# Final expert's last down-projection weight load split into two transfers, with filler matmuls before the last down-projection pieces

A Trainium2 kernel in raw Bass, reviewed for correctness before it was run.

## The reference

~~~python
import math
import jax, jax.numpy as jnp
from jax import lax
import numpy as np
D_MODEL = 1024
BATCH = 1
SEQ = 256
DEPTH = 1
N_META = 16
S5_GROUP = 16
S5_GROUPS = 32
S5_WIDTH = S5_GROUP * S5_GROUPS
S5_STATE = 64
DT_MIN = 0.001
DT_MAX = 0.1
HG_HEADS = 4
HG_HEAD_DIM = 128
HG_WIDTH = HG_HEADS * HG_HEAD_DIM
CHUNK = 64
N_BRANCH = 2
IN_WIDTH = S5_WIDTH + 4 * HG_WIDTH + N_BRANCH * D_MODEL
IN_SPLITS = (S5_WIDTH, S5_WIDTH + HG_WIDTH, S5_WIDTH + 2 * HG_WIDTH,
             S5_WIDTH + 3 * HG_WIDTH, S5_WIDTH + 4 * HG_WIDTH)
N_EXPERTS = 32
TOP_K = 4
D_EXPERT = D_MODEL
SWIGLU_ALPHA = 1.702
SWIGLU_LIMIT = 7.0
MOE_BLOCK = 256
EPS = 1e-6
kernel_name = "hybrid_s5_hgrn2_moe_meta"
def rmsnorm(x, gain):
    x32 = x.astype(jnp.float32)
    y = x32 * lax.rsqrt(jnp.mean(x32 * x32, axis=-1, keepdims=True) + EPS)
    return (y * gain.astype(jnp.float32)).astype(x.dtype)
def s5_mixer(u, lam_re, lam_im, log_dt, b_re, b_im, c_re, c_im, d_skip, w_glu):
    f32 = jnp.float32
    bsz, seq_len, _ = u.shape
    u32 = u.astype(f32).reshape(bsz, seq_len, S5_GROUPS, S5_GROUP)
    lam = lax.complex(lam_re.astype(f32), lam_im.astype(f32))
    dt = jnp.exp(log_dt.astype(f32))[:, None]
    lam_bar = jnp.exp(lam * dt)
    b_mat = lax.complex(b_re.astype(f32), b_im.astype(f32))
    b_bar = ((lam_bar - 1.0) / lam)[:, :, None] * b_mat
    bu = jnp.einsum('gph,blgh->blgp', b_bar, u32.astype(jnp.complex64))
    a = jnp.broadcast_to(lam_bar, bu.shape)
    def combine(left, right):
        a_l, b_l = left
        a_r, b_r = right
        return a_r * a_l, a_r * b_l + b_r
    _, states = lax.associative_scan(combine, (a, bu), axis=1)
    c_mat = lax.complex(c_re.astype(f32), c_im.astype(f32))
    y = jnp.real(jnp.einsum('ghp,blgp->blgh', c_mat, states)) + d_skip.astype(f32) * u32
    y = jax.nn.gelu(y.reshape(bsz, seq_len, S5_WIDTH))
    return y * jax.nn.sigmoid(y @ w_glu.astype(f32))
def hgrn2_mixer(q, fpre, v, g, lb, gn_gain):
    f32 = jnp.float32
    bsz, seq_len, _ = q.shape
    f = lb + (1.0 - lb) * jax.nn.sigmoid(fpre.astype(f32))
    logf = jnp.log(f)
    k = 1.0 - f
    q = jax.nn.silu(q.astype(f32))
    v = v.astype(f32)
    pad = CHUNK - N_META
    def to_chunks(t):
        t = jnp.pad(t, ((0, 0), (pad, 0), (0, 0)))
        n_chunks = t.shape[1] // CHUNK
        t = t.reshape(bsz, n_chunks, CHUNK, HG_HEADS, HG_HEAD_DIM)
        return t.transpose(1, 0, 3, 2, 4)
    qc, kc, vc, lc = to_chunks(q), to_chunks(k), to_chunks(v), to_chunks(logf)
    bc = jnp.cumsum(lc, axis=3)
    causal = jnp.tril(jnp.ones((CHUNK, CHUNK), dtype=bool))[:, :, None]
    def step(state, inp):
        qi, ki, vi, bi = inp
        diff = bi[:, :, :, None, :] - bi[:, :, None, :, :]
        decay = jnp.exp(jnp.where(causal, diff, -jnp.inf))
        scores = jnp.einsum('bhid,bhjd,bhijd->bhij', qi, ki, decay)
        o = scores @ vi + jnp.einsum('bhid,bhde->bhie', qi * jnp.exp(bi), state)
        b_last = bi[:, :, -1:, :]
        state = (jnp.exp(b_last[:, :, 0, :, None]) * state
                 + jnp.einsum('bhjd,bhje->bhde', ki * jnp.exp(b_last - bi), vi))
        return state, o
    s0 = jnp.zeros((bsz, HG_HEADS, HG_HEAD_DIM, HG_HEAD_DIM), f32)
    _, o = lax.scan(step, s0, (qc, kc, vc, bc))
    o = o.transpose(1, 0, 3, 2, 4).reshape(bsz, -1, HG_HEADS, HG_HEAD_DIM)[:, pad:]
    o = o * lax.rsqrt(jnp.mean(o * o, axis=-1, keepdims=True) + EPS)
    o = o.reshape(bsz, seq_len, HG_WIDTH) * gn_gain.astype(f32)
    return o * jax.nn.silu(g.astype(f32))
def moe(xn, w_router, b_router, w_gate_up, b_gate_up, w_down, b_down):
    f32 = jnp.float32
    bsz, seq_len, d = xn.shape
    tokens = xn.reshape(-1, d)
    n_tok = tokens.shape[0]
    logits = (tokens @ w_router + b_router).astype(f32)
    top_logits, top_idx = lax.top_k(logits, TOP_K)
    top_w = jax.nn.softmax(top_logits, axis=-1)
    n_assign = n_tok * TOP_K
    flat_e = top_idx.reshape(-1).astype(jnp.int32)
    flat_tok = jnp.repeat(jnp.arange(n_tok, dtype=jnp.int32), TOP_K)
    flat_w = top_w.reshape(-1)
    order = jnp.argsort(flat_e)
    sorted_e = flat_e[order]
    counts = jnp.bincount(flat_e, length=N_EXPERTS).astype(jnp.int32)
    padded = (counts + MOE_BLOCK - 1) // MOE_BLOCK * MOE_BLOCK
    padded_end = jnp.cumsum(padded)
    padded_start = padded_end - padded
    start = jnp.cumsum(counts) - counts
    rank = jnp.arange(n_assign, dtype=jnp.int32) - start[sorted_e]
    dest = padded_start[sorted_e] + rank
    n_blocks = -(-n_assign // MOE_BLOCK) + N_EXPERTS
    n_rows = n_blocks * MOE_BLOCK
    row_tok = jnp.full((n_rows,), n_tok, dtype=jnp.int32).at[dest].set(flat_tok[order])
    row_w = jnp.zeros((n_rows,), f32).at[dest].set(flat_w[order])
    block_start = jnp.arange(n_blocks, dtype=jnp.int32) * MOE_BLOCK
    block_e = jnp.minimum(jnp.searchsorted(padded_end, block_start, side='right'), N_EXPERTS - 1)
    tokens_pad = jnp.concatenate([tokens, jnp.zeros((1, d), tokens.dtype)], axis=0)
    x_rows = tokens_pad[row_tok].reshape(n_blocks, MOE_BLOCK, d)
    def expert_block(args):
        xb, e = args
        gu = xb @ w_gate_up[e] + b_gate_up[e]
        gate = jnp.minimum(gu[:, ::2], SWIGLU_LIMIT)
        up = jnp.clip(gu[:, 1::2], -SWIGLU_LIMIT, SWIGLU_LIMIT)
        glu = gate * jax.nn.sigmoid(gate * SWIGLU_ALPHA)
        return ((up + 1.0) * glu) @ w_down[e] + b_down[e]
    y_rows = lax.map(expert_block, (x_rows, block_e)).reshape(n_rows, d)
    y = jax.ops.segment_sum(y_rows * row_w[:, None].astype(y_rows.dtype), row_tok,
                            num_segments=n_tok + 1)[:n_tok]
    return y.reshape(bsz, seq_len, d).astype(xn.dtype)
def setup_inputs(seed: int = 0) -> dict:
    key = jax.random.key(seed)
    ks = jax.random.split(key, 32)
    f32 = jnp.float32
    nrm = lambda k, shape, scale: jax.random.normal(k, shape, f32) * scale
    L_ = DEPTH
    x = jax.random.normal(ks[0], (BATCH, SEQ, D_MODEL), f32)
    meta_tokens = nrm(ks[1], (N_META, D_MODEL), 1.0)
    norm1_gain = 1.0 + nrm(ks[2], (L_, D_MODEL), 0.02)
    w_in = nrm(ks[3], (L_, D_MODEL, IN_WIDTH), D_MODEL ** -0.5)
    s5_lambda_re = -0.5 * jnp.exp(nrm(ks[4], (L_, S5_GROUPS, S5_STATE), 0.01))
    s5_lambda_im = (jnp.pi * jnp.arange(S5_STATE, dtype=f32))[None, None, :] + nrm(ks[5], (L_, S5_GROUPS, S5_STATE), 0.01)
    s5_log_dt = jax.random.uniform(ks[6], (L_, S5_GROUPS), f32, math.log(DT_MIN), math.log(DT_MAX))
    s5_b_re = nrm(ks[7], (L_, S5_GROUPS, S5_STATE, S5_GROUP), (2 * S5_GROUP) ** -0.5)
    s5_b_im = nrm(ks[8], (L_, S5_GROUPS, S5_STATE, S5_GROUP), (2 * S5_GROUP) ** -0.5)
    s5_c_re = nrm(ks[9], (L_, S5_GROUPS, S5_GROUP, S5_STATE), (2 * S5_STATE) ** -0.5)
    s5_c_im = nrm(ks[10], (L_, S5_GROUPS, S5_GROUP, S5_STATE), (2 * S5_STATE) ** -0.5)
    s5_d = nrm(ks[11], (L_, S5_GROUPS, S5_GROUP), 1.0)
    s5_w_glu = nrm(ks[12], (L_, S5_WIDTH, S5_WIDTH), S5_WIDTH ** -0.5)
    hgrn_lb_logits = nrm(ks[13], (L_ + 1, HG_WIDTH), 0.1)
    hgrn_norm_gain = 1.0 + nrm(ks[14], (L_, HG_WIDTH), 0.02)
    w_branch_s5 = nrm(ks[15], (L_, S5_WIDTH, D_MODEL), S5_WIDTH ** -0.5)
    w_branch_hgrn = nrm(ks[16], (L_, HG_WIDTH, D_MODEL), HG_WIDTH ** -0.5)
    w_out = nrm(ks[17], (L_, D_MODEL, D_MODEL), D_MODEL ** -0.5)
    norm2_gain = 1.0 + nrm(ks[18], (L_, D_MODEL), 0.02)
    w_router = nrm(ks[19], (L_, D_MODEL, N_EXPERTS), D_MODEL ** -0.5)
    b_router = nrm(ks[20], (L_, N_EXPERTS), 0.01)
    w_gate_up = nrm(ks[21], (L_, N_EXPERTS, D_MODEL, 2 * D_EXPERT), D_MODEL ** -0.5)
    b_gate_up = nrm(ks[22], (L_, N_EXPERTS, 2 * D_EXPERT), 0.01)
    w_down = nrm(ks[23], (L_, N_EXPERTS, D_EXPERT, D_MODEL), D_EXPERT ** -0.5)
    b_down = nrm(ks[24], (L_, N_EXPERTS, D_MODEL), 0.01)
    final_norm_gain = 1.0 + nrm(ks[25], (D_MODEL,), 0.02)
    return {"x": x, "meta_tokens": meta_tokens, "norm1_gain": norm1_gain, "w_in": w_in,
            "s5_lambda_re": s5_lambda_re, "s5_lambda_im": s5_lambda_im, "s5_log_dt": s5_log_dt,
            "s5_b_re": s5_b_re, "s5_b_im": s5_b_im, "s5_c_re": s5_c_re, "s5_c_im": s5_c_im,
            "s5_d": s5_d, "s5_w_glu": s5_w_glu, "hgrn_lb_logits": hgrn_lb_logits,
            "hgrn_norm_gain": hgrn_norm_gain, "w_branch_s5": w_branch_s5, "w_branch_hgrn": w_branch_hgrn,
            "w_out": w_out, "norm2_gain": norm2_gain, "w_router": w_router, "b_router": b_router,
            "w_gate_up": w_gate_up, "b_gate_up": b_gate_up, "w_down": w_down, "b_down": b_down,
            "final_norm_gain": final_norm_gain}
def reference(x, meta_tokens, norm1_gain, w_in, s5_lambda_re, s5_lambda_im, s5_log_dt,
              s5_b_re, s5_b_im, s5_c_re, s5_c_im, s5_d, s5_w_glu, hgrn_lb_logits,
              hgrn_norm_gain, w_branch_s5, w_branch_hgrn, w_out, norm2_gain, w_router, b_router,
              w_gate_up, b_gate_up, w_down, b_down, final_norm_gain):
    f32 = jnp.float32
    bsz = x.shape[0]
    meta = jnp.broadcast_to(meta_tokens[None].astype(x.dtype), (bsz, N_META, D_MODEL))
    h = jnp.concatenate([meta, x], axis=1)
    lower_bounds = jnp.cumsum(jax.nn.softmax(hgrn_lb_logits.astype(f32), axis=0), axis=0)
    for l in range(DEPTH):
        xn = rmsnorm(h, norm1_gain[l])
        proj = xn @ w_in[l]
        u, q, fpre, v, og, gates = jnp.split(proj, IN_SPLITS, axis=-1)
        y_s5 = s5_mixer(u, s5_lambda_re[l], s5_lambda_im[l], s5_log_dt[l], s5_b_re[l], s5_b_im[l],
                        s5_c_re[l], s5_c_im[l], s5_d[l], s5_w_glu[l])
        y_hg = hgrn2_mixer(q, fpre, v, og, lower_bounds[l], hgrn_norm_gain[l])
        gate_s5, gate_hg = jnp.split(jax.nn.sigmoid(gates.astype(f32)), N_BRANCH, axis=-1)
        merged = (gate_s5 * (y_s5 @ w_branch_s5[l].astype(f32))
                  + gate_hg * (y_hg @ w_branch_hgrn[l].astype(f32)))
        h = h + merged.astype(h.dtype) @ w_out[l]
        h = h + moe(rmsnorm(h, norm2_gain[l]), w_router[l], b_router[l], w_gate_up[l],
                    b_gate_up[l], w_down[l], b_down[l])
    y = rmsnorm(h, final_norm_gain)[:, N_META:]
    return y
_drawn_inputs = setup_inputs
def setup_inputs(seed=0):
    import zlib
    import numpy as np
    out = dict(_drawn_inputs(seed))
    spreads = {}
    factors = {'s5_lambda_re': 200.0,
     'hgrn_lb_logits': 3.065,
     'hgrn_norm_gain': 2.841,
     'b_gate_up': 8.0,
     'b_down': 8.0,
     'final_norm_gain': 21.922,
     's5_lambda_im': 27.776,
     's5_log_dt': 31.496,
     's5_b_re': 34.928,
     's5_b_im': 52.752,
     's5_c_re': 27.056,
     's5_c_im': 25.032}
    for name, (base, spread) in spreads.items():
        noise = np.random.default_rng([zlib.crc32(name.encode()), seed]).standard_normal(out[name].shape)
        drawn = base * np.exp(spread * noise) if base else spread * noise
        out[name] = __import__('jax').numpy.asarray(drawn.astype(out[name].dtype))
    for name, factor in factors.items():
        out[name] = (out[name] * factor).astype(out[name].dtype)
    return out
~~~

## The kernel before

This version passed the check below.

Parts that the change does not touch are left out, as marked.

~~~python
from contextlib import ExitStack
import numpy as np
import concourse.bass as bass
from concourse import mybir
F32 = mybir.dt.float32
I32 = mybir.dt.int32
U32 = mybir.dt.uint32
BF16 = mybir.dt.bfloat16
ALU = mybir.AluOpType
ACT = mybir.ActivationFunctionType
AX = mybir.AxisListType.X
P = 128
META, SEQ = 16, 256
TOK = META + SEQ
D = 1024
KD = D // P
W5 = 512
KW = W5 // P
HEADS = 4
STATES = 32 * 64
ST = STATES // P
TT = SEQ // P
E = 32
TOPK = 4
SLOTS = 64
EXTRA = 20
ITEMS = E + EXTRA
UP, DOWN = 4, 2
PIECES = UP + DOWN
PC = 4096
PLACES = 10
HEAD, ROUND = 2, 5
HOME = [4, 5, 2, 3, 8, 9, 6, 7, 0, 1]
RING = 8
EPS = 1e-6
LIMIT = 7.0
LEVELS = [64, 32, 16, 8, 4, 2, 1]
MAGIC = 1.5 * 2.0 ** 23
TWO_PI = 6.2831850
GELU_C = 2 * 0.7978845608028654
C_ID, C_TRI, C_MASK = 0, P, 2 * P
C_T = C_MASK + len(LEVELS) * 64
C_IE = C_T + TOK
C_IS = C_IE + E
C_GC = C_IS + SLOTS
C_GB = C_GC + 4
C_PI = C_GB + 2
C_SEL = C_PI + 1
C_ALL = C_SEL + META
# ... lines 50 to 69 left out
def build(nc, a, out):
    with ExitStack() as ctx:
        def sb(name, shape, dt=F32):
            return ctx.enter_context(nc.sbuf_tensor(name, shape, dt))
        def sem(name):
            return ctx.enter_context(nc.semaphore(name))
        ringf = sb("ring", [P, RING * PC])
        cst = sb("cst", [P, C_ALL])
        x = sb("x", [P, TT, D])
# ... lines 79 to 88 left out
        def at(t, lo, *dims):
            n = int(np.prod(dims))
            v = t[:, lo:lo + n]
            if len(dims) == 1:
                return v
            names = "abcd"[:len(dims)]
            return v.rearrange("p (%s) -> p %s" % (" ".join(names), " ".join(names)),
                               **{k: d for k, d in zip(names, dims)})
        gatesf, w_mix = mixed[:, 0:2 * KD * SEQ], mixed[:, 2 * KD * SEQ:14336]
        gates = gatesf.rearrange("p (a b) -> p a b", a=2 * KD)
        BEYOND = 6144
        def home(place, n=1):
            if HOME[place] < RING:
                return ringf[:, HOME[place] * PC:(HOME[place] + n) * PC]
            lo = BEYOND + (HOME[place] - RING) * PC
            return mixed[:, lo:lo + n * PC]
        prow = early[0:24, 0:P]
        grow1 = early[0:8, P:2 * P]
        grow = early[0:2, 2 * P:6 * P]
        SPLIT = 3 * E
# ... lines 109 to 114 left out
        iota_s = cst[:, C_IS:C_IS + SLOTS]
        L0 = 6 * PC
        xnT = at(ringf, L0, KD, TOK)
        uT = at(ringf, L0 + 2176, KW, TOK)
        v_m = ringf[0:META, L0 + 3264:L0 + 3264 + W5]
        L1 = 7 * PC
        v_a = at(ringf, L1, TT, W5)
        ogT = at(ringf, L1 + 1024, KW, SEQ)
        blk = at(ringf, L1 + 2048, 4, 4, P)
        win = [at(ringf, s * 4096, KD, 512) for s in range(2)]
        qT = at(ringf, 2 * PC, KW, SEQ)
        kT = at(ringf, 2 * PC + 1024, KW, TOK)
        bT = at(ringf, 2 * PC + 2112, KW, TOK)
        xmn = ringf[0:META, 2 * PC:2 * PC + D]
        xm = ringf[0:META, 2 * PC + 1024:2 * PC + 1024 + D]
        s5r = at(ringf[0:ST], 2 * PC + 2112, 8, P)
        s5w = at(ringf, 2 * PC + 3136, 9, ST)
        B0 = 3 * PC
        NT = TOK
        work = [at(ringf, B0 + i * NT, NT) for i in range(17)]
# ... lines 135 to 166 left out
        kc = at(ringf, M0 + 10768, 1024)
        dec = [at(ringf, M0 + 4672, 1024), at(ringf, 2 * PC + 3072, 1024)]
        tmpl = at(rout, 512, 8, 64)
        khTm = rout[0:META, 0:W5]
# ... lines 171 to 194 left out
        ohb = cst[0:SPLIT, C_MASK + 640:C_MASK + 640 + SLOTS // 2].bitcast(BF16)
        fgain = ringf[:, HOME[2] * PC:HOME[2] * PC + D]
        gain1, gain2, gain_x = pcol[:, 0:8], pcol[:, 8:16], pcol[:, 32:40]
        banks = [ctx.enter_context(nc.psum_tensor(f"ps{2 * i}", [P, 1024], F32)) for i in range(4)]
        ps = [banks[i // 2][:, 512 * (i % 2):512 * (i % 2) + 512] for i in range(8)]
        lg, ex, mask = ([rout[:, 64 * j + 32 * t:64 * j + 32 * t + E] for t in range(TT)] for j in range(3))
        mx = [rout[:, 320 + 8 * t:328 + 8 * t] for t in range(TT)]
        nmx = [rout[:, 336 + t:337 + t] for t in range(TT)]
        den = [rout[:, 338 + t:339 + t] for t in range(TT)]
        ixf = [rout[:, 340 + 4 * t:344 + 4 * t] for t in range(TT)]
        cnt, cx, first = (rout[0:E, 348 + j:349 + j] for j in range(3))
        neg = rout[0:E, 352:352 + P]
        oh = rout[0:E, 480:480 + ITEMS + 2]
        oh_up = [rout[E * g:E * (g + 1), 480:480 + ITEMS + 2] for g in range(1, 4)]
        oh_all = rout[:, 480:480 + ITEMS + 2]
        ohc = rout[0:E, 534:534 + EXTRA]
        j3 = rout[0:E, 576:576 + 3 * EXTRA]
        half = rout[0:1, 636:638]
        slT = rout[0:E, 640:640 + SEQ]
        wtT = rout[0:E, 896:896 + SEQ]
        islot = at(rout, 1152, TT, ITEMS + 2)
        iwt = at(rout, 1264, TT, ITEMS + 2)
        slot, wt = ([table[:, t, 0:E] for t in range(TT)] for table in (islot, iwt))
        s = {}
        for n in """consts xload0 xload1 meta rows ident_in gain1_in gain1_turned gain1_ready s5rows bload cload glu_w branch5_w branchh_w out_w expert_rows
                    router_w router_b lastgain win0 win0_rest win1 out_stored
                    ones_set u_moved xs_ready turned_x xnT_ready turned_m
                    rows_turned s5rows_turned s5cols_ready s5r_exp s5r_ang s5r_sin s5r_v
                    bz_ready b_turned b_laid c_turned c_laid
                    proj proj_free bu bu_free ph rounded sines xs5 ysum
                    gelu_in gelu_sig g5_ready glu_mm glu_sig q_sig og_sig logf
                    kq_ready kc_ready og_gated c_ready decay_in decay_out level_in level_mm level_used diag_mm
                    eb_out kh_in kh_exp kh_ready kh_turned khT_ready st_mm st1_ready stot_ready
                    qe_ready o_mm o2_ready ms_mm yh_ready y5_ready gate_sig br_mm mrg_ready wo_mm
                    x2_ready logit_mm logits_in exped mask_ready
                    rank_mm slot_ready tr_mm cnt_ready start_mm oh_ready item_mm idx_ready
                    rms_out pcol_in inv_m xm_ready ohb_used mixed sum_turned sumT_ready wrt_ready inv_ready count_ready og_used first_picks
                    pick_ready gathered xg_ready gate_in gate_sg h_done
                    ct_mm ct_ready ysl_ready comb0 comb1 piece_used w_last xgs_ready xg_turned
                    grow_in down_bias
                    acol dch ach w_gate w_up ohb_ready h_turned hT_ready w_pickw var_in root_out bias_rounded bias_left bias_ready""".split():
            s[n] = sem(n)
        landed = [sem(f"landed{i}") for i in range(PLACES)]
        x_d = a["x"].rearrange("b (t p) d -> p (b t) d", p=P)
        win_d = a["w_in"].rearrange("l (k p) n -> p (l k) n", p=P)
        gu_d = a["w_gate_up"].rearrange("l e (i p u j) n -> p (l e i) u (j n)", i=UP // 2, p=P, u=2)
        gu2_d = a["w_gate_up"].rearrange("l e (i p j) n -> p (l e i) (j n)", i=UP // 2, p=P)
        dn_d = a["w_down"].rearrange("l e (p i q) n -> p (l e) i (q n)", i=DOWN, p=P)
        dn2_d = a["w_down"].rearrange("l e (p q) n -> p (l e) (q n)", p=P)
        GROUPS = [0, 2, 1, 3, 4, 5, 6, 7, 8]
        NG = len(GROUPS)
        V_GROUP = 3
        SUM_PARTS = (NG, 0)
        PROJ = [(n, m) for n in range(NG) for m in range(3 if GROUPS[n] == V_GROUP else 4)]
        PROJ.insert(PROJ.index((V_GROUP + 1, 1)), SUM_PARTS)
        LOOP_TILES = [(3, 1), (2, 1), (2, 1), (1, 2), (2, 1), (2, 1), (2, 1), (2, 0)]
        def load_piece(q, e, r, i=None):
            i, place = r % PIECES if i is None else i, r % PLACES
            if i < UP:
                q.dma_start(home(place).rearrange("p (a n) -> p a n", a=1), gu_d[:, bass.ds(e * (UP // 2) + i // 2, 1), i % 2, :])\
                    .then_inc(landed[place], 16)
            else:
                q.dma_start(home(place).rearrange("p (a n) -> p a n", a=1), dn_d[:, bass.ds(e, 1), i - UP, :])\
                    .then_inc(landed[place], 16)
        def load_pair(q, e, r):
            i, place = r % PIECES, r % PLACES
            src = gu2_d[:, bass.ds(e * (UP // 2) + i // 2, 1), :] if i < UP else dn2_d[:, bass.ds(e, 1), :]
            q.dma_start(home(place, 2).rearrange("p (a n) -> p a n", a=1), src).then_inc(landed[place], 16)
        ALONE = PLACES + ROUND * PIECES
        LAST_ALONE = ALONE - UP - PIECES
        BEFORE_LAST = HEAD + ROUND - 2
        LAST_SLOTS = [(j, i) for j in range(2) for i in range(UP)] + [(j, UP + i) for j in range(2) for i in range(DOWN)]
        def slot_of(m, i, last):
            if last and m >= BEFORE_LAST:
                return BEFORE_LAST * PIECES + LAST_SLOTS.index((m - BEFORE_LAST, i))
            return m * PIECES + i
        def in_pair(r):
            return r % (ROUND * PIECES) // 2 != PLACES // 2
        def landing(r, q, last):
            turns = 16 * (r // PLACES + 1)
            if q is None:
                return turns
            if r % 2 == 0:
                return q * (16 * ROUND * PIECES // PLACES) + turns
            if in_pair(r) and not (last and r >= LAST_ALONE):
                return None
            once_more = 16 * (ALONE // PLACES) + 16
            if r % PLACES != 1:
                return once_more
            return q * 16 + once_more + (16 if last and r > LAST_ALONE + PLACES else 0)
        block = ctx.enter_context(nc.Block())
        @block.sync
        def _(sp):
            for t in range(TT):
                sp.dma_start(x[:, t, :], x_d[:, t, :]).then_inc(s["xload%d" % t], 16)
            for n in range(NG):
# ... lines 291 to 306 left out
                    for g in range(3):
                        sp.dma_start(bias_in[E * g:E * (g + 1), :], a["b_gate_up"].rearrange("l e n -> (l e) n")).then_inc(s["expert_rows"], 16)
                if n == 4:
                    sp.dma_start(w_b5, a["w_branch_s5"].rearrange("l (k p) n -> p (l k) n", p=P)).then_inc(s["branch5_w"], 16)
                if n == 5:
                    sp.dma_start(w_bh, a["w_branch_hgrn"].rearrange("l (k p) n -> p (l k) n", p=P)).then_inc(s["branchh_w"], 16)
            sp.wait_ge(s["proj"], len(PROJ))
            sp.dma_start(w_out, a["w_out"].rearrange("l (k p) n -> p (l k) n", p=P)).then_inc(s["out_w"], 16)
            sp.wait_ge(s["o_mm"], 1)
            for r in (0, 1, 2):
                load_piece(sp, 0, r)
            sp.wait_ge(s["og_used"], 1)
            load_piece(sp, 1, 7)
            sp.wait_ge(s["yh_ready"], 2)
            sp.wait_ge(s["br_mm"], 8)
            for r in (3, 4):
                load_piece(sp, 0, r)
            sp.wait_ge(s["br_mm"], 16)
            sp.dma_start(wrt, a["w_router"].rearrange("l (k p) n -> p (l k) n", p=P)).then_inc(s["router_w"], 16)
            sp.dma_start(brt, a["b_router"].to_broadcast([P, E])).then_inc(s["router_b"], 16)
            load_piece(sp, 0, 5)
            sp.wait_ge(s["ysl_ready"], 1)
            for h in range(2):
                sp.dma_start(ysl[SLOTS * h:SLOTS * h + E, :],
                             a["b_down"].rearrange("l e n -> (l e) n")[:, 512 * h:512 * h + 512]).then_inc(s["down_bias"], 16)
            sp.wait_ge(s["wo_mm"], 5)
            for r in (6, 8, 9):
                load_piece(sp, 1, r)
            for r in range(PLACES, PLACES + ROUND * PIECES):
                sp.wait_ge(s["piece_used"], r - PLACES + 1)
                load_piece(sp, r // PIECES, r)
            sp.wait_ge(s["idx_ready"], 1)
            rounds = sp.value_load(idx[0:1, ITEMS + 2:ITEMS + 3], min_val=(E - HEAD) // ROUND, max_val=(ITEMS - HEAD) // ROUND)
            def load_last_two(q):
                for n, (j, i) in enumerate(LAST_SLOTS):
                    r = BEFORE_LAST * PIECES + n
                    if i in (0, UP):
                        e = sp.value_load(idx[0:1, bass.ds(q * ROUND + BEFORE_LAST + j, 1)], min_val=0, max_val=E - 1)
                    sp.wait_ge(s["piece_used"], q * (ROUND * PIECES) + (r - PLACES + 1))
                    load_piece(sp, e, r, i)
            def load_more(q, lo, hi, last=False):
                e = None
                for r in range(lo, hi):
                    if e is None or r % PIECES == 0:
                        e = sp.value_load(idx[0:1, bass.ds(q * ROUND + r // PIECES, 1)], min_val=0, max_val=E - 1)
                    if not in_pair(r) or (last and r >= LAST_ALONE):
                        sp.wait_ge(s["piece_used"], q * (ROUND * PIECES) + (r - PLACES + 1))
                        load_piece(sp, e, r)
                    elif r % 2 == 0:
                        sp.wait_ge(s["piece_used"], q * (ROUND * PIECES) + (r - PLACES + 2))
                        load_pair(sp, e, r)
            last_round = sp.value_load(idx[0:1, ITEMS + 3:ITEMS + 4], min_val=(E - HEAD) // ROUND - 1, max_val=(ITEMS - HEAD) // ROUND - 1)
            with sp.Fori(1, last_round) as q:
                load_more(q, PLACES, ALONE)
            load_more(last_round, PLACES, BEFORE_LAST * PIECES, True)
            load_last_two(last_round)
            sp.wait_ge(s["piece_used"], rounds * (ROUND * PIECES) + (HEAD * PIECES - PLACES + 1))
            sp.dma_start(fgain, a["final_norm_gain"].rearrange("(o n) -> o n", o=1).to_broadcast([P, D])).then_inc(s["lastgain"], 16)
            for t in range(TT):
                for b in range(2):
                    hs = slice(512 * b, 512 * b + 512)
                    sp.wait_ge(s["w_last"], 2 * t + b + 1)
                    sp.dma_start(out.rearrange("b (t p) d -> p (b t) d", p=P)[:, t, hs], x2[:, t, hs]).then_inc(s["out_stored"], 16)
            sp.wait_ge(s["out_stored"], 16 * 2 * TT)
        @block.gpsimd
        def _(pool):
            nc.gpsimd.memset(ones[:, :], 1.0).then_inc(s["ones_set"], 1)
            pr = lambda n, k: a[n].rearrange("l (k p) -> (l k) p", p=P)
            pool.dma_start(xm[:, :], a["meta_tokens"]).then_inc(s["meta"], 16)
            pool.dma_start(prow[0:8, :], pr("norm2_gain", 8)).then_inc(s["rows"], 16)
            pool.dma_start(prow[8:16, :], pr("hgrn_lb_logits", 8)).then_inc(s["rows"], 16)
            pool.dma_start(prow[16:20, :], pr("hgrn_norm_gain", 4)).then_inc(s["rows"], 16)
            pool.dma_start(grow, a["norm2_gain"].rearrange("l (i c) -> (l i) c", c=4 * P)).then_inc(s["grow_in"], 16)
            pool.dma_start(prow[20:24, :], a["s5_d"].rearrange("l (k g) h -> (l k) (g h)", k=4)).then_inc(s["rows"], 16)
            for m in range(KW):
                pool.wait_ge(s["proj_free"], m + 1)
                if m:
                    pool.wait_ge(s["u_moved"], 32 * m)
                for h in range(2):
# ... lines 386 to 388 left out
            pool.wait_ge(s["gain1_turned"], 1)
            nc.gpsimd.tensor_copy(bias_parts, bias_in).then_inc(s["bias_rounded"], 1)
            pool.wait_ge(s["bias_rounded"], 1)
            nc.gpsimd.tensor_tensor(out=bias_in, in0=bias_in, in1=bias_parts, op=ALU.subtract).then_inc(s["bias_left"], 1)
            pool.wait_ge(s["bias_left"], 1)
            nc.gpsimd.tensor_copy(bias_parts[E:2 * E, :], bias_in[E:2 * E, :])
            nc.gpsimd.tensor_copy(bias_parts[2 * E:3 * E, :], bias_in[2 * E:3 * E, :]).then_inc(s["bias_rounded"], 1)
            pool.wait_ge(s["bias_rounded"], 2)
            nc.gpsimd.tensor_tensor(out=bias_in[2 * E:3 * E, :], in0=bias_in[2 * E:3 * E, :], in1=bias_parts[2 * E:3 * E, :], op=ALU.subtract)\
                .then_inc(s["bias_left"], 1)
            pool.wait_ge(s["bias_left"], 2)
            nc.gpsimd.tensor_copy(bias_parts[2 * E:3 * E, :], bias_in[2 * E:3 * E, :]).then_inc(s["bias_ready"], 1)
        @block.scalar
        def _(act):
            n_ach = [0]
            def link(ins):
                n_ach[0] += 1
                ins.then_inc(s["ach"], 1)
                act.wait_ge(s["ach"], n_ach[0])
            def f(o, i, fn, **k):
                return nc.scalar.activation(o, i, fn, **k)
# ... lines 410 to 414 left out
            def root(n, v):
                act.wait_ge(s["var_in"], n)
                f(v, v, ACT.Sqrt).then_inc(s["root_out"], 1)
            def mean_root(v, n):
                return f(v, v, ACT.Sqrt, scale=1.0 / D, bias=zero_c[0:n, 2:3])
            nc.scalar.preload_act_table(ACT.Sqrt)
            act.wait_ge(s["var_in"], 1)
            mean_root(small[:, 4:5], P).then_inc(s["root_out"], 1)
            act.wait_ge(s["xload1"], 16)
            link(f(xsq[1], x[:, 1, :], ACT.Square, accum_out=small[:, 5:6]))
            mean_root(small[:, 5:6], P).then_inc(s["root_out"], 1)
            act.wait_ge(s["meta"], 16)
            link(f(xmn, xm[:, :], ACT.Square, accum_out=small[0:META, 8:9]))
            mean_root(small[0:META, 8:9], META).then_inc(s["root_out"], 1)
            act.wait_ge(s["s5rows"], 48)
            f(s5r[:, 2, :].rearrange("p (g n) -> p g n", g=2), small[0:ST, 0:2].unsqueeze(2).to_broadcast([ST, 2, 64]), ACT.Exp)\
# ... lines 431 to 466 left out
            def next_proj(n=1):
                for _ in range(n):
                    if len(dsts) == KD:
                        act.wait_ge(s["bias_ready"], 1)
                    d = dsts.pop(0)
                    proj_copy(*d) if isinstance(d, tuple) else proj_copy(d)
# ... lines 473 to 486 left out
            for i in range(ST):
# ... lines 488 to 498 left out
                if i == 0:
# ... lines 500 to 502 left out
                    last.then_inc(s["c_laid"], 1)
                if i % 2 == 1 and i < ST - 1:
                    next_proj(before - 1)
                if i == ST - 2:
                    act.wait_ge(s["acol"], 1)
                    link(f(small[:, 20:24], small[:, 16:20], ACT.Sigmoid, scale=-1.0))
                    f(small[:, 24:28], small[:, 20:24], ACT.Identity, scale=-1.0, bias=ones[:, 0:1])
# ... lines 510 to 544 left out
            while dsts:
                next_proj()
            act.wait_ge(s["proj_free"], len(PROJ))
            for b in range(4):
                f(gates[:, 4 * b:4 * b + 4, :], gates[:, 4 * b:4 * b + 4, :], ACT.Sigmoid).then_inc(s["gate_sig"], 1)
# ... lines 550 to 605 left out
            nc.scalar.preload_act_table(ACT.Sqrt)
            act.wait_ge(s["piece_used"], last_item * PIECES + UP)
            f(ysl, ps[2][:, :], ACT.Copy).then_inc(s["ysl_ready"], 1)
            combine_parts(n_items)
            act.wait_ge(s["piece_used"], n_items * PIECES)
            f(ysl, ps[2][:, :], ACT.Copy).then_inc(s["ysl_ready"], 1)
            for t in range(TT):
                act.wait_ge(s[("comb0", "comb1")[t]], n_items + 1)
                link(f(squares, banks[3 - t][:, :], ACT.Square, accum_out=small[:, 40 + t:41 + t]))
                f(small[:, 40 + t:41 + t], small[:, 40 + t:41 + t], ACT.Sqrt, scale=1.0 / D, bias=zero_c[:, 2:3])\
                    .then_inc(s["root_out"], 1)
        @block.tensor
        def _(pe):
            def mm(o, l, r, start, stop):
                return nc.tensor.matmul(o, l, r, start=start, stop=stop, skip_group_check=True)
            def tr(o, i, n=P):
                return nc.tensor.transpose(o, i, ident[0:n, 0:n])
            def keep_warm(n, bank=2):
                for _ in range(n):
                    mm(ps[bank][:, 0:P], ones[:, :], ones[:, :], True, True)
# ... lines 626 to 780 left out
            for h in range(HEADS):
                hs = slice(h * P, (h + 1) * P)
                last = mm(ps[7][:, hs], khT[:, h, :], v_a[:, 0, hs], h == 0, h == 3)
            last.then_inc(s["st_mm"], 1)
# ... lines 785 to 796 left out
            def branch(br, m):
                w, y = ((w_b5, y5), (w_bh, yh))[br]
                b, j = m // 2, m % 2
                for k in range(KW):
                    last = mm(ps[4 * br + b][:, j * SEQ:(j + 1) * SEQ], w[:, k, m * P:(m + 1) * P], y[:, k, :],
                              k == 0 and j == 0, k == KW - 1)
                last.then_inc(s["br_mm"], 1)
            pe.wait_ge(s["branch5_w"], 16)
            pe.wait_ge(s["y5_ready"], 1)
            pe.wait_ge(s["proj_free"], len(PROJ))
            pe.wait_ge(s["level_used"], 7)
            branch(0, 0)
# ... lines 809 to 818 left out
            def times_w_out(t, lo, hi, bank):
                for k in range(KD):
                    if t == 0 and lo == 0 and k % 2 == 0:
                        pe.wait_ge(s["mrg_ready"], k // 2 + 1)
                    last = mm(ps[bank][:, 0:hi - lo], mrg[:, k, t * P:(t + 1) * P], w_out[:, k, lo:hi], k == 0, k == KD - 1)
# ... lines 824 to 865 left out
            gather_part(0)
            pe.wait_ge(s["bias_ready"], 1)
            pe.wait_ge(s["ohb_ready"], 1)
            add_bias(0)
            add_bias(1).then_inc(s["ohb_used"], 1)
            keep_warm(2)
            pe.wait_ge(s["mask_ready"], 2)
            mm(ps[5][:, 64:64 + E], tri, mask[1], True, False)
# ... lines 874 to 915 left out
            def turn_last(w1, bank=0):
                pe.wait_ge(s["w_pickw"], w1)
                for t in range(TT):
                    last = tr(ps[bank][:, t * P:(t + 1) * P], pickw[:, t, :, :].rearrange("p a b -> p (a b)"))
                last.then_inc(s["ct_mm"], 1)
            def add_last(w, first=False):
                pe.wait_ge(s["ct_ready"], w + 1)
                pe.wait_ge(s["ysl_ready"], w + 1)
                for t, sm in ((0, "comb0"), (1, "comb1")):
                    for b in range(2):
                        hs = slice(SLOTS * b, SLOTS * (b + 1))
                        last = mm(ps[(6, 4)[t] + b][:, :], ctr[hs, t * P:(t + 1) * P], ysl[hs, :], first, True)
                    last.then_inc(s[sm], 1)
            turn_gathered(0, 7)
            def add_tokens(t, b):
                mm(ps[(6, 4)[t] + b][:, :], ident, x[:, t, 512 * b:512 * b + 512], False, True)
            def landed_piece(m, i, q, last):
                r = slot_of(m, i, last)
                count = landing(r, q, last)
                if count is not None:
                    pe.wait_ge(landed[r % PLACES], count)
                return home(r % PLACES)
            def gate_up(m, w, q=None, last=False):
                pe.wait_ge(s["xg_ready"], w + 1)
                if m > 0:
                    pe.wait_ge(s["ohb_ready"], w + 1)
                    pe.wait_ge(s["ct_ready"], w + 1)
                    add_bias(0)
                    add_bias(1).then_inc(s["ohb_used"], 1)
                for i in range(UP):
                    piece = landed_piece(m, i, q, last).rearrange("p (j b c h x) -> p j b h c x", j=2, b=2, h=2, x=8)
                    for j in range(2):
                        for b in range(2):
                            for h in range(2):
                                end = mm(ps[b][SLOTS * h:SLOTS * (h + 1), :], xgT[:, i % 2, j, i // 2, :], piece[:, j, b, h, :, :],
                                         False, i == UP - 1 and j == 1)
                    end.then_inc(s["piece_used"], 1)
                    if q is None and i == 1 and m >= HEAD + ROUND - 4:
                        add_tokens((m - 3) // 2, (m - 3) % 2)
                    if m == 1 and i == 0:
                        first_of_further()
                    if m == 1 and i == 2:
                        slots_in_rows()
                    if q is None and m == 2 and i == 0:
                        further_items()
            def turn_h(w):
                pe.wait_ge(s["h_done"], w + 1)
                for c in range(4):
                    end = tr(ps[3][:, c * P:(c + 1) * P], up.rearrange("p (c q) -> p q c", q=4)[:, c, :])
                end.then_inc(s["h_turned"], 1)
            def down(m, w, q=None, last=False):
                pe.wait_ge(s["hT_ready"], w + 1)
                for i in range(DOWN):
                    piece = landed_piece(m, UP + i, q, last)
                    for c in range(4):
                        for h in range(2):
                            end = mm(ps[2][SLOTS * h:SLOTS * (h + 1), :], hT[:, c, i, :],
                                     piece[:, c * D + 512 * h:c * D + 512 * h + 512], i == 0 and c == 0, i == DOWN - 1 and c == 3)
                    end.then_inc(s["piece_used"], 1)
            def item(m, q=None, last=False):
                w = m if q is None else pe.snap(q * ROUND + m)
                on = (lambda v: v) if q is None else pe.snap
                gate_up(m, w, q, last)
                gather(on(w + 1), 2)
                if m == 0:
                    turn_last(1, 3)
                    pe.wait_ge(s["down_bias"], 32)
                add_last(w, m == 0)
                turn_h(w)
                turn_gathered(on(w + 1), 1)
                turn_last(on(w + 2))
                down(m, w, q, last)
            def last_two(q):
                w0 = pe.snap(q * ROUND + BEFORE_LAST)
                w1 = pe.snap(q * ROUND + BEFORE_LAST + 1)
                gate_up(BEFORE_LAST, w0, q, True)
                gather(w1, 2)
                add_last(w0)
                turn_h(w0)
                turn_gathered(w1, 1)
                turn_last(pe.snap(w0 + 2))
                gate_up(BEFORE_LAST + 1, w1, q, True)
                down(BEFORE_LAST, w0, q, True)
                turn_h(w1)
                add_last(w1)
                turn_last(pe.snap(w1 + 2))
                down(BEFORE_LAST + 1, w1, q, True)
            for m in range(HEAD + ROUND):
                item(m)
            pe.wait_ge(s["count_ready"], 1)
            n_rounds = pe.value_load(idx[0:1, ITEMS + 2:ITEMS + 3], min_val=(E - HEAD) // ROUND, max_val=(ITEMS - HEAD) // ROUND)
            last_round = pe.value_load(idx[0:1, ITEMS + 3:ITEMS + 4], min_val=(E - HEAD) // ROUND - 1, max_val=(ITEMS - HEAD) // ROUND - 1)
            with pe.Fori(1, last_round) as q:
                for m in range(HEAD, HEAD + ROUND):
                    item(m, q)
            for m in range(HEAD, BEFORE_LAST):
                item(m, last_round, True)
            last_two(last_round)
            add_last(n_rounds * ROUND + HEAD)
        @block.vector
        def _(dve):
            n_dch = [0]
            V = nc.vector
            def link(ins):
                n_dch[0] += 1
                ins.then_inc(s["dch"], 1)
                dve.wait_ge(s["dch"], n_dch[0])
            def tt(o, i0, i1, op):
                return V.tensor_tensor(out=o, in0=i0, in1=i1, op=op)
# ... lines 1025 to 1030 left out
            MU, AD, SU = ALU.mult, ALU.add, ALU.subtract
# ... lines 1032 to 1035 left out
            def scaled(n, v, inv, dst, src):
                dve.wait_ge(s["root_out"], n)
                link(V.reciprocal(inv, v))
                return ts(dst, src, inv, None, MU)
# ... lines 1040 to 1043 left out
            dve.wait_ge(s["xload0"], 16)
            V.tensor_tensor_reduce(xsq[0], x[:, 0, :], x[:, 0, :], 1.0, 0.0, MU, AD, small[:, 4:5]).then_inc(s["var_in"], 1)
            scaled(1, small[:, 4:5], small[:, 6:7], xs[0], x[:, 0, :]).then_inc(s["xs_ready"], 1)
            dve.wait_ge(s["gain1_turned"], 1)
# ... lines 1048 to 1057 left out
            C = lambda j: s5w[:, j, :]
# ... lines 1059 to 1095 left out
            def mark(ins):
                n_dch[0] += 1
                ins.then_inc(s["dch"], 1)
                return n_dch[0]
            def after(n):
                dve.wait_ge(s["dch"], n)
            def fraction(i):
                dve.wait_ge(s["ph"], i + 1)
# ... lines 1104 to 1123 left out
            dve.wait_ge(s["pcol_in"], 1)
            tt(small[:, 16:20], pcol[:, 20:24], pcol[:, 16:20], SU).then_inc(s["acol"], 1)
            dve.wait_ge(s["b_turned"], 1)
            for c in range(2):
                last = V.tensor_copy(blk[:, c, :, :], ps[2 + c][:, :].rearrange("p (a n) -> p a n", a=4))
            last.then_inc(s["b_laid"], 1)
            fraction(1)
            z = slice(META, TOK)
            for i in range(ST):
                re, im = ps[2 + 2 * (i % 2)][:, 0:TOK], ps[3 + 2 * (i % 2)][:, 0:TOK]
# ... lines 1134 to 1157 left out
                if i == 0:
                    dve.wait_ge(s["c_turned"], 1)
                if i >= 8 and i % 4 == 0:
                    dve.wait_ge(s["ysum"], i // 4 - 1)
                after(n02)
# ... lines 1163 to 1304 left out
            def expert_of(w):
                return V.tensor_copy(ohb, oh_all[0:SPLIT, bass.ds(w, 1)].to_broadcast([SPLIT, SLOTS]))
            expert_of(0).then_inc(s["ohb_ready"], 1)
            def add_mixers(n, t, lo, hi, bank):
                dve.wait_ge(s["wo_mm"], n)
                tt(x[:, t, lo:hi], ps[bank][:, 0:hi - lo], x[:, t, lo:hi], AD).then_inc(s["mixed"], 1)
            def second_norm(t):
                link(V.tensor_tensor_reduce(x2[:, t, :], x[:, t, :], x[:, t, :], 1.0, 0.0, MU, AD, small[:, 32 + t:33 + t]))
                ts(small[:, 32 + t:33 + t], small[:, 32 + t:33 + t], 1.0 / D, EPS, MU, AD).then_inc(s["var_in"], 1)
            def inverse(t):
                dve.wait_ge(s["root_out"], 4 + t)
                V.reciprocal(small[:, 34 + t:35 + t], small[:, 32 + t:33 + t]).then_inc(s["inv_ready"], 1)
            def chosen(t):
# ... lines 1318 to 1385 left out
            for t in range(TT):
                last = V.tensor_copy(pickw[:, t, :, 0:E], wt[t].unsqueeze(1).to_broadcast([P, 2, E]))
            last.then_inc(s["w_pickw"], 1)
            def weights_of(w):
                dve.wait_ge(s["ct_mm"], w + 1)
                for t in range(TT):
                    for h in range(2):
                        last = ts(pickw[:, t, h, :], iota_s, islot[:, t, bass.ds(w, 1)], iwt[:, t, bass.ds(w, 1)],
                                  ALU.is_equal, MU)
                last.then_inc(s["w_pickw"], 1)
            def one_item(w, more=True):
                if more:
                    picks(w + 1).then_inc(s["pick_ready"], 1)
                dve.wait_ge(s["piece_used"], w * PIECES + (UP if more else UP - DOWN))
                pair = [ps[b][:, :].rearrange("p (f g) -> p g f", g=2) for b in range(2)]
                for b in range(2):
                    last = ts(gt[:, 256 * b:256 * (b + 1)], pair[b][:, 0, :], LIMIT, None, ALU.min)
                last.then_inc(s["gate_in"], 1)
                for b in range(2):
                    last = ts(up[:, 256 * b:256 * (b + 1)], pair[b][:, 1, :], LIMIT, -LIMIT, ALU.min, ALU.max)
                last.then_inc(s["w_gate"], 1)
                dve.wait_ge(s["w_gate"], w + 1)
                stt(up, up, 1.0, gt, AD, MU).then_inc(s["w_up"], 1)
                dve.wait_ge(s["w_up"], w + 1)
                dve.wait_ge(s["gate_sg"], w + 1)
                tt(up, up, sgm, MU).then_inc(s["h_done"], 1)
                weights_of(w)
                dve.wait_ge(s["h_turned"], w + 1)
                V.tensor_copy(hT, ps[3][:, :].rearrange("p (a b c) -> p a b c", a=4, b=2)).then_inc(s["hT_ready"], 1)
                if more:
                    take_gathered(w + 1, 1)
                if more:
                    dve.wait_ge(s["ohb_used"], w + 1)
                    expert_of(w + 1).then_inc(s["ohb_ready"], 1)
            one_item(0)
            dve.wait_ge(s["start_mm"], 1)
# ... lines 1422 to 1428 left out
            ts(idx[0:1, ITEMS + 4:ITEMS + 5], half[:, 0:1], float(ROUND), float(E - 2), MU, AD)
            ts(idx[0:1, ITEMS:ITEMS + 1], half[:, 0:1], float(ROUND), float(E), MU, AD).then_inc(s["count_ready"], 1)
            js, ja, jb = (j3[:, EXTRA * k:EXTRA * (k + 1)] for k in range(3))
            link(ts(js, iota_e[0:E, 0:EXTRA], first, None, SU))
# ... lines 1433 to 1456 left out
            for t in range(TT):
                dve.wait_ge(s["root_out"], 6 + t)
                link(V.reciprocal(small[:, 42 + t:43 + t], small[:, 40 + t:41 + t]))
                for b in range(2):
                    hs = slice(512 * b, 512 * b + 512)
                    stt(x2[:, t, hs], ps[(6, 4)[t] + b], small[:, 42 + t:43 + t], fgain[:, hs], MU, MU).then_inc(s["w_last"], 1)
_INS = ["x", "meta_tokens", "norm1_gain", "w_in", "s5_lambda_re", "s5_lambda_im", "s5_log_dt", "s5_b_re",
# ... lines 1464 to 1466 left out
def kernel(**inputs):
# ... lines 1468 to 1473 left out
    for n, v in arrays.items():
        feeds[f"in_{n}"] = v
        views[n] = nc.dram_tensor(f"in_{n}", v.shape, mybir.dt.from_np(v.dtype), kind="ExternalInput").ap()
    out = nc.dram_tensor("out_0", (1, SEQ, D), F32, kind="ExternalOutput").ap()
# ... lines 1478 to 1481 left out
~~~

## The change

The tail of the kernel waits for the last weight piece to arrive before its final down-projection can finish. This version loads that piece as two half-width transfers, each with its own semaphore, so the tensor engine can start on the first two column blocks while the second half is still in flight. It also issues a few filler matmuls into an idle PSUM bank before each down piece of the last item, so that the array stays clocked up during the wait.

~~~diff
--- before.py
+++ after.py
@@ -231,9 +231,9 @@
                     rms_out pcol_in inv_m xm_ready ohb_used mixed sum_turned sumT_ready wrt_ready inv_ready count_ready og_used first_picks
                     pick_ready gathered xg_ready gate_in gate_sg h_done
                     ct_mm ct_ready ysl_ready comb0 comb1 piece_used w_last xgs_ready xg_turned
                     grow_in down_bias
-                    acol dch ach w_gate w_up ohb_ready h_turned hT_ready w_pickw var_in root_out bias_rounded bias_left bias_ready""".split():
+                    acol dch ach w_gate w_up ohb_ready h_turned hT_ready w_pickw var_in root_out last_half bias_rounded bias_left bias_ready""".split():
             s[n] = sem(n)
         landed = [sem(f"landed{i}") for i in range(PLACES)]
         x_d = a["x"].rearrange("b (t p) d -> p (b t) d", p=P)
         win_d = a["w_in"].rearrange("l (k p) n -> p (l k) n", p=P)
@@ -342,9 +342,15 @@
                     r = BEFORE_LAST * PIECES + n
                     if i in (0, UP):
                         e = sp.value_load(idx[0:1, bass.ds(q * ROUND + BEFORE_LAST + j, 1)], min_val=0, max_val=E - 1)
                     sp.wait_ge(s["piece_used"], q * (ROUND * PIECES) + (r - PLACES + 1))
-                    load_piece(sp, e, r, i)
+                    if n + 1 < len(LAST_SLOTS):
+                        load_piece(sp, e, r, i)
+                        continue
+                    for half, landing_of in ((0, landed[r % PLACES]), (1, s["last_half"])):
+                        cols = slice(PC // 2 * half, PC // 2 * (half + 1))
+                        sp.dma_start(home(r % PLACES)[:, cols].rearrange("p (a n) -> p a n", a=1), dn_d[:, bass.ds(e, 1), i - UP, cols])\
+                            .then_inc(landing_of, 16)
             def load_more(q, lo, hi, last=False):
                 e = None
                 for r in range(lo, hi):
                     if e is None or r % PIECES == 0:
@@ -965,10 +971,14 @@
                 end.then_inc(s["h_turned"], 1)
             def down(m, w, q=None, last=False):
                 pe.wait_ge(s["hT_ready"], w + 1)
                 for i in range(DOWN):
+                    if last and m > BEFORE_LAST:
+                        keep_warm(3, 1)
                     piece = landed_piece(m, UP + i, q, last)
                     for c in range(4):
+                        if last and m > BEFORE_LAST and i == DOWN - 1 and c == 2:
+                            pe.wait_ge(s["last_half"], 16)
                         for h in range(2):
                             end = mm(ps[2][SLOTS * h:SLOTS * (h + 1), :], hT[:, c, i, :],
                                      piece[:, c * D + 512 * h:c * D + 512 * h + 512], i == 0 and c == 0, i == DOWN - 1 and c == 3)
                     end.then_inc(s["piece_used"], 1)
~~~

## The check

The check is the build for the chip, then a run in the instruction-level simulator with its race detector on. The run must end, and the outputs must be finite and agree with the reference within bounds. The ways it can end:

A. it passes
B. a data race: two accesses to the same memory (SBUF, PSUM or DRAM) that nothing orders, a PSUM bank conflict among them
C. a semaphore race: a wait that different increments can meet, or an increment or clear that is not ordered with a wait and can change what the wait sees
D. deadlock or hang: instructions wait on each other for ever, whether the build finds the cycle, the simulator stops, or the run times out
E. NaN or inf turns up in an output or on the way
F. wrong values: finite, but they differ from the reference by more than the check allows
G. a read of memory that was never written or still holds another tile's data, or an access out of bounds
H. the build refuses the kernel: no space, an operand or instruction that the hardware rules do not allow, or a check of the builder such as low-precision accumulation
I. the chip stops the program with an error

## The review, before the run

**Which load is split.** `BEFORE_LAST` is 2+5-2 = 5 and `LAST_SLOTS` has 12 entries. The branch past `continue` is therefore reached only at n = 11, where (j, i) = (1, 5) and r = 41, place 1. On the tensor side, `slot_of(6, 5, True)` gives 30 + 11 = 41, the same slot. `down` takes its new paths only for `last and m > BEFORE_LAST`, so for m = 6 alone, outside the `Fori`.

**Counts on `landed[1]`.** For r = 41, `in_pair` is false because 11//2 = 5. `landing` returns q\*16 + 80 + 16, since 41 > `LAST_ALONE` + `PLACES` = 40. The old single DMA added 16 to `landed[1]`. The first half now adds the same 16, and the second half adds nothing there. No later wait on place 1 exists.

**Counts on `last_half`.** There is one increment of 16, because `load_last_two` is called once, and one wait for 16. No other DMA shares this semaphore, so a partial count cannot be mistaken for a full one.

**Which columns each wait covers.** The halves are columns 0..2047 and 2048..4095. The matmuls read `piece[:, c * D + 512 * h:...]`, so c = 0, 1 end at 2047 and c = 2 starts at 2048. The wait sits at `i == DOWN - 1 and c == 2`, ahead of both h matmuls, and c = 3 follows in program order. For i = 0, slot 40 is still one piece under `landed[0]`.

**Overwriting place 1.** Both halves are issued after `piece_used` reaches q\*30 + 32. That is the second gate/up piece of item 5, which is r = 31, the previous tenant of place 1. The tensor engine had waited for that tenant to land, so the earlier DMA write is ordered too. The later `fgain` load goes to `HOME[2]` = 2, away from home 5.

**Shapes.** The destination is [128, 2048] viewed as [128, 1, 2048]. The source `dn_d[:, bass.ds(e, 1), 1, cols]` is [128, 1, 2048], and (q n) is contiguous, so the cut falls between q = 1 and q = 2. `e` was loaded at n = 10 (i = `UP`, j = 1) and still belongs to item 6. The local `half` does not disturb the outer `half`, which only the vector closure uses.

**Filler matmuls into `ps[1]`.** This is the riskiest addition, because `ps[1]` holds gate/up results.
- The last item's readers are the vector `ts` instructions on `pair[1]`. The `up` reads are closed by `w_gate`. The `gt` reads are closed by `gate_in`, then `gate_sg`. Both precede `h_done`.
- The tensor engine waits for `h_done` in `turn_h(w1)` and for `hT_ready` at the head of `down`, so all reads have finished.
- `turn_last` uses bank 0, `turn_h` bank 3, `down` bank 2 and the combine banks 4 to 7. The final reads are `banks[3 - t]`, which are 4 to 7.
- `ps[0]` and `ps[1]` share a tensor but are separate 2 KiB banks. A scalar-engine read of the turned weights in bank 0 does not meet this write.
- `start=True` clears written-bits only in bank 1, where no group is open. The skill's PSUM page limits that clear to the bank holding the output. The open group in bank 2 survives the second filler burst between i = 0 and i = 1.

**Operand `ones`.** It is set by `memset` and already used by `keep_warm(2)` earlier. Its declaration is among the omitted lines. A later reuse of that memory is the one thing the shown code cannot exclude, though its values would reach only the dead bank.

**Deadlock.** The second half is issued with no wait after the first, so the new tensor wait depends only on a DMA already queued. The scalar waits on `piece_used` keep their totals: still one increment per piece.

**Semaphore budget.** There were 145 named plus 10 `landed`; now 156 in all, against the 256 on the core, of which some are reserved.

**Numerics.** The matmuls into bank 2 keep the same order and the same start and stop flags, so results are unchanged.

The place deserving least trust is the filler write to `ps[1]`, and it is ordered by `h_done` and `hT_ready`.

Chances: A 94%, B 2%, C 1%, D 0.5%, E 0.3%, F 0.5%, G 0.5%, H 1%, I 0.2%.

Forecast: A.

## The result

The version passed the check. It also gave the right result on a Trainium2 chip.

## An earlier try

An earlier version of this change failed with a data race:

~~~text
PsumBankConflict: PSUM bank conflict (core 0): Activation READ(ps0) and the earlier PE WRITE(ps0) both use PSUM bank 0, partitions 0-31, and nothing orders them: the earlier instruction is PE instruction #2923 and engine Activation is only synchronized with PE instructions through #2920. Two engines may not access one 2048-byte PSUM bank within the same 32-partition quadrant at the same time, reads included and whether or not their bytes overlap (here partitions 0-127 on PE and 0-127 on Activation): the bank is one single-ported RAM per partition and the hardware does not arbitrate. On trn2 the NEFF runs to completion and NRT reports TRAINIUM_NC_ERROR_TYPE_PSUM_COLLISION (NRT_EXEC_COMPLETED_WITH_ERR, code 1004), a colliding read can return corrupted data and a colliding Activation or DVE write is mostly dropped; measured for every pairing of a PE write, an Activation read or write and a DVE read or write in one block, clean across quadrants and across banks. Order the two with a semaphore wait, or put them on different banks. (neuron-cc's scheduler fences such pairs, in a pass concourse does not run; Tile serializes the accesses to each PSUM bank.)
[cut]
~~~

From that version to this one:

~~~diff
--- before.py
+++ after.py
@@ -967,19 +967,19 @@
             def turn_h(w):
                 pe.wait_ge(s["h_done"], w + 1)
                 for c in range(4):
                     end = tr(ps[3][:, c * P:(c + 1) * P], up.rearrange("p (c q) -> p q c", q=4)[:, c, :])
                 end.then_inc(s["h_turned"], 1)
             def down(m, w, q=None, last=False):
                 pe.wait_ge(s["hT_ready"], w + 1)
                 for i in range(DOWN):
                     if last and m > BEFORE_LAST:
-                        keep_warm(3, 0)
+                        keep_warm(3, 1)
                     piece = landed_piece(m, UP + i, q, last)
                     for c in range(4):
                         if last and m > BEFORE_LAST and i == DOWN - 1 and c == 2:
                             pe.wait_ge(s["last_half"], 16)
                         for h in range(2):
                             end = mm(ps[2][SLOTS * h:SLOTS * (h + 1), :], hT[:, c, i, :],
                                      piece[:, c * D + 512 * h:c * D + 512 * h + 512], i == 0 and c == 0, i == DOWN - 1 and c == 3)
                     end.then_inc(s["piece_used"], 1)
             def item(m, q=None, last=False):
~~~

## Which parts matter

Each of these was run through the same check:

- the change without its part at lines 346 to 346 (from `load_piece(sp, e, r, i)`) of the kernel before: deadlocked ("DeadlockException: Deadlock detected! / simulate(): machine quiescent with 34 timeline(s) still parked — deadlock: /   core 0 I-1254: parked on SemWait { wait: SyncWait { sync_type: semaphore, id: 225, ant_name: Some("piece_used"), wait_mode: sem_ge_reg, wait_value: None, wait_reg: Some("Activation_tmp_1251") }, receive_overhead_ns: 8 }")
- the change without its part at lines 969 to 971 (from `piece = landed_piece(m, UP + i, q, last)`) of the kernel before: failed with a data race ("RaceCondition: Single-core race (core 0) / READ(ring) without proper synchronization with prior op WRITE(ring) that updates last_half to 16, but this READ only waited on last_half >= 0. The prior op is SDMA packets on HWDGE queue of SP (qSPDynamicHW) engines 0,1,2,3,4,5,6,7,8,9,10,11,12,13,14,15 (#155 on engine 0). / Prior Instruction I-753 :  SP DMACopy out=[dt.float32@ring_set+22528:[[32768, 128], [1, 2048]], R64[SP_bcreg0_lo:SP_bcreg0_hi]] in=[dt.float32@in_w_down_set:R[SP_tmp_751][[8192, 128], [1, 2048]], R64[SP_bcreg0_lo:SP_bcreg0_hi]] queue=qSPDyna")

## Why

The riskiest place is the bank that the filler matmuls write. `keep_warm(3, 1)` writes columns 0 to 127 of `ps[1]` on all 128 partitions, and nothing new orders it. It is safe because existing waits have already retired every printed reader of that bank.

The printed readers of `ps[1]` in the last item are the vector reads through `pair[1]`; the read in `take_gathered(w + 1, 1)` comes an item earlier, and `gate_up` waits for `xg_ready` behind it. The `up` reads come before `dve.wait_ge(s["w_gate"], w + 1)`. The `gt` reads come before `gate_in`, and `gate_sg` is awaited before `h_done` is raised. The tensor engine waits for `h_done` in `turn_h(w1)`. It then waits `pe.wait_ge(s["hT_ready"], w + 1)` before the first filler burst. After that point the printed code uses bank 1 for nothing but the fillers.

The earlier try shows how small the slip is. With `keep_warm(3, 0)` the check stopped on a bank 0 conflict between "Activation READ(ps0) and the earlier PE WRITE(ps0)". In `last_two`, `turn_last(pe.snap(w1 + 2))` transposes into `ps[0]` just before `down(BEFORE_LAST + 1, ...)`. A scalar read of that bank follows the turn; its line is among those left out. In `down`, the one wait between the turn and the first filler is `hT_ready`, which the vector engine raises and which does not cover that scalar read. For the items after the first, `gate_up` waits `pe.wait_ge(s["ct_ready"], w + 1)` before it writes banks 0 and 1, and the filler had no such wait. Moving to bank 1 was the only change to a version that then passed.

The second risk is the new semaphore. The first half raises `landed[1]` by the 16 that `landing(41, q, True)` counts on, and the second half raises only `last_half`. The halves divide at column 2048. The matmuls with c = 0, 1 end at 2047, and the wait stands before c = 2.

Both ends are needed, as the runs with a part left out show:

- Without the tensor-side part, the detector reports a read of `ring` that "only waited on last_half >= 0". The write it names starts at `ring_set+22528`, which is 5 × 4096 + 2048, the second half of home 5. The landing count for the first half therefore does not cover the second.
- Without the split load, nothing raises `last_half`. The tensor engine reaches `pe.wait_ge(s["last_half"], 16)` in its last `down` and never passes it, so that piece's `piece_used` increment, further down the same code, never comes. The scalar engine's `act.wait_ge(s["piece_used"], n_items * PIECES)` needs it. The printed park is a scalar wait on `piece_used` with its value in a register, which fits; the message does not print the value.

The third risk is overwriting place 1. Both halves go out after `piece_used` reaches q·30 + 32, when slot 31, the earlier tenant, has been consumed.

The values do not change. The matmuls into `ps[2]` keep their order and flags. A filler's `start=True` clears written-bits only in its own bank, so the group left open in bank 2 between the two pieces keeps its sum.

Some things are not settled. The part with the wait left out also contained the filler, so neither was tested alone: the split without the filler is not run, nor is the filler in bank 0 behind a `ct_ready` wait. No timing is printed, so any gain from the change is not shown.

## On a chip

The version also gave the right result on a Trainium2 chip, so correctness does not rest on the simulator alone. What remains open is whether three fillers per piece keep the array at full clock: the Trainium skill's page "TensorE: Matmul & The Clock Gate" describes a free-running activity window of about 3.4 µs, and no timing of this kernel is shown.

## The review in hindsight

The forecast was right, and two steps decided it. One was the list of bank users: "`turn_last` uses bank 0, `turn_h` bank 3, `down` bank 2 and the combine banks 4 to 7", followed by the remark that a scalar read of the turned weights in bank 0 does not meet the write to bank 1. That is the conflict on which the earlier try with `keep_warm(3, 0)` stopped.

The other was the counting of `last_half`: one increment of 16, one wait for 16, and a cut at column 2048 that matches c = 2. The runs with a part left out confirm that this pairing is needed on both sides.

The review also named the filler write as the place deserving least trust, which is where the earlier try had failed. The scalar-engine lines for that read were left out, so its statement about who reads bank 0 was an inference; the tool message bears it out as to the engine and the bank.

## What to carry to other kernels

Filler matmuls write PSUM for real, so before choosing their bank list every engine that may still read or write it, including reads of a transpose issued just before, and any accumulation group still open there. Results that nobody needs do not make the write harmless: the Trainium skill's PSUM page says an engine pair meeting in one bank and quadrant collides even on different bytes. When one load is split in two, give the added half a semaphore of its own, leave the old count unchanged, and place the new wait before the first instruction that reads past the cut. Leaving out either end showed up as a race or a deadlock.
